# A change to a kernel

A Trainium2 kernel in raw Bass. Each change is traced through the code before it is run; then its result is given, and at the end why.

## The inputs

From the reference program:

~~~python
D_MODEL = 2048
BATCH = 1
SEQ = 256
DEPTH = 2
DEC_BATCH = 8
DEC_SEQ = 8
PAST_LEN = 2048
PAGE_SIZE = 128
N_EVEN = (DEPTH + 1) // 2
N_ODD = DEPTH // 2
NORM_EPS = 1e-5
NEG_INF = -1e30
SSD_INNER = D_MODEL
SSD_HEADDIM = 64
SSD_HEADS = SSD_INNER // SSD_HEADDIM
SSD_GROUPS = 4
SSD_STATE = 128
SSD_CONV = 4
SSD_CHUNK = 128
CONV_CH = SSD_INNER + 2 * SSD_GROUPS * SSD_STATE
SC_DIM = D_MODEL
SC_WIDTH = 3
EV_SPLITS = [SSD_INNER, CONV_CH, SSD_HEADS, SC_DIM, SC_DIM, SC_DIM, SC_DIM]
EV_IN = sum(EV_SPLITS)
EV_MIX = SSD_INNER + SC_DIM
ATT_HEADS = 16
KV_HEADS = 4
HEAD_DIM = 128
Q_PER_KV = ATT_HEADS // KV_HEADS
ATT_Q = ATT_HEADS * HEAD_DIM
ATT_KV = KV_HEADS * HEAD_DIM
ATT_IN = 2 * ATT_Q + 2 * ATT_KV
MOBA_BLOCK = 256
MOBA_TOPK = 3
MOBA_QCHUNK = 16
PAGES_PER_BLOCK = MOBA_BLOCK // PAGE_SIZE
N_MEM = 256
CA_HEADS = 4
CA_HEAD_DIM = 128
CA_W = CA_HEADS * CA_HEAD_DIM
kernel_name = 'hybrid_ssd_shortconv_moba_memxattn_step'
~~~

The reference program's inputs, by name, type and shape:

~~~text
x_prompt: float32 [1, 256, 2048]
x_sample: float32 [8, 8, 2048]
mem_prompt: float32 [1, 256, 2048]
cache_k: float32 [1, 160, 128, 4, 128]
cache_v: float32 [1, 160, 128, 4, 128]
page_table: int32 [8, 16]
state_conv: float32 [1, 8, 3, 3072]
state_ssm: float32 [1, 8, 32, 64, 128]
state_sc: float32 [1, 8, 2, 2048]
cache_mem_k: float32 [2, 8, 256, 4, 128]
cache_mem_v: float32 [2, 8, 256, 4, 128]
norm_mix_w: float32 [2, 2048]
norm_cross_w: float32 [2, 2048]
norm_mem_w: float32 [2, 2048]
final_norm_w: float32 [2048]
ev_w_in: float32 [1, 2048, 13344]
ev_conv_w: float32 [1, 4, 3072]
ev_conv_b: float32 [1, 3072]
ev_dt_bias: float32 [1, 32]
ev_a_log: float32 [1, 32]
ev_d_skip: float32 [1, 32]
ev_norm_w: float32 [1, 2048]
ev_sc_w: float32 [1, 3, 2048]
ev_w_out: float32 [1, 4096, 2048]
od_w_in: float32 [1, 2048, 5120]
od_w_out: float32 [1, 2048, 2048]
ca_w_q: float32 [2, 2048, 1024]
ca_w_kv: float32 [2, 2048, 1024]
ca_w_out: float32 [2, 512, 2048]
~~~

## The kernel

This version passes the check below. Parts that the changes do not touch are left out, as marked.

~~~python
from contextlib import ExitStack, contextmanager
import numpy as np
import concourse.bass as bass
from concourse import mybir
F32 = mybir.dt.float32
F32R = mybir.dt.float32r
I32 = mybir.dt.int32
ACT = mybir.ActivationFunctionType
ALU = mybir.AluOpType
AX = mybir.AxisListType
ds = bass.ds
D = 2048
KC = D // 128
# ... lines 14 to 19 left out
SSD_HEADS, HD, GROUPS, NST = 32, 64, 4, 128
# ... lines 21 to 74 left out
        self.src, self.through = [], []
        self.tile_bank, self.prior = [], []
# ... lines 77 to 85 left out
    def at(self, name, kb, shape, dtype=F32):
        return self.nc.alloc_sbuf_tensor_at(name, shape, dtype, offset=BASE + int(kb * KB))
# ... lines 88 to 101 left out
class Proj:
# ... lines 103 to 166 left out
            for k in ks:
                for w, x in ((hi, rhs(k)[0]), (hi, rhs(k)[1]), (lo, rhs(k)[0])):
                    m = e.nc.tensor.matmul(out, w[:, k, :], x, start=False, stop=k == ks[-1] and w is lo, skip_group_check=True)
            m.then_inc(e.pe_tile, 1)
    def done(self, eng, t):
        eng.wait_ge(self.e.pe_tile, self.tile0 + t + 1)
class MemProj:
    def __init__(self, e, w):
        self.e = e
        self.slot0 = self.tile0 = len(e.tile_bank)
        wv = w.rearrange("(c p) n -> p c n", p=128)
        for i in range(8):
            half, g = divmod(i, 4)
            e.src.append((wv[:, 4 * g:4 * g + 4, 512 * half:512 * half + 512], 512))
            e.through.append(self.tile0 + i + 1)
            e.prior.append(None)
            e.tile_bank.append(2 * half + g % 2)
    def slot(self, pe, i, split):
        e, n, (half, g) = self.e, self.slot0 + i, divmod(i, 4)
        hi, lo = [w[:].rearrange("p (k n) -> p k n", n=512) for w in (e.w_high[n % HI], e.w_low[n % RAW])]
        pe.wait_ge(e.w_hi, n + 1)
        for m in range(2):
            out, cs = e.bank[2 * half + m][:], slice(128 * m, 128 * m + 128)
            for k in range(4):
                for part in range(2):
                    e.nc.tensor.matmul(out, split[part][:, 4 * g + k, cs], hi[:, k, :], start=g == 0 and k == 0 and part == 0,
                                       stop=False, skip_group_check=True)
        pe.wait_ge(e.w_lo, n + 1)
        for m in range(2):
            out, cs = e.bank[2 * half + m][:], slice(128 * m, 128 * m + 128)
            for k in range(4):
                t = e.nc.tensor.matmul(out, split[0][:, 4 * g + k, cs], lo[:, k, :], start=False, stop=g == 3 and k == 3, skip_group_check=True)
        t.then_inc(e.pe_tile, 1)
    def done(self, eng, i):
        eng.wait_ge(self.e.pe_tile, self.tile0 + i + 1)
def columns(w, offs):
    wv = w.rearrange("(c p) n -> p c n", p=128)
    return [wv[:, :, o:o + 128] for o in offs]
def wide_columns(w):
    wv = w.rearrange("(c p) n -> p c n", p=128)
    return [wv[:, :, 512 * j:512 * j + 512] for j in range(4)]
class Chain:
    def __init__(self, sem):
        self.sem, self.n = sem, 0
    def put(self, ins):
        ins.then_inc(self.sem, 1)
        self.n += 1
        return self.n
    def hold(self, eng, n=None):
        eng.wait_ge(self.sem, self.n if n is None else n)
class Fills:
    def __init__(self, e, s, banks):
        self.e, self.s, self.banks = e, s, banks
        self.items, self.nth, self.count = [], [], {"v": 0, "s": 0}
    def add(self, eng, parts, rows, width, out):
        self.items.append((eng, parts, rows, width, out))
        self.count[eng] += 1
        self.nth.append(self.count[eng])
        return len(self.items) - 1
    def out_of(self, eng, f):
        eng.wait_ge(self.s["out_" + self.items[f][0]], self.nth[f])
    def tensor(self, pe, f):
        nb = len(self.banks)
        _, parts, rows, _, _ = self.items[f]
        if f >= nb:
            self.out_of(pe, f - nb)
        for col, src, k, m in parts:
            t = self.e.nc.tensor.transpose(self.e.bank[self.banks[f % nb]][0:m, col:col + k], src, self.e.ident[0:k, 0:k])
        t.then_inc(self.s["turned"], 1)
    def copy(self, eng, f):
        who, _, rows, width, out = self.items[f]
        src = self.e.bank[self.banks[f % len(self.banks)]][0:rows, 0:width]
        if len(out.shape) == 3:
            src = src.rearrange("p (a b) -> p a b", a=out.shape[1])
        eng.wait_ge(self.s["turned"], f + 1)
        if who == "s":
            self.e.nc.scalar.activation(out, src, ACT.Copy).then_inc(self.s["out_s"], 1)
        else:
            self.e.nc.vector.tensor_copy(out, src).then_inc(self.s["out_v"], 1)
class Opening:
# ... lines 247 to 253 stand in the diff
        s = self.s = e.sems("open", self.SEMS)
        self.rows, self.wrows = e.at("vec_rows", 204, [128, 3, 128]), e.at("mem_w_rows", 205.5, [32, 128])
        self.mr = e.at("mem_rows", 84, [128, 2, D])
        self.xr = e.at("x_rows", 124, [128, 3, D])
        self.junk = e.at("squares_out", 16, [128, D])
        self.kvrows = e.at("kv_rows", 148, [128, 2, 2, 512])
        self.mem_split = [e.at("mem_hi", 156, [128, KC, NM], F32R), e.at("mem_lo", 172, [128, KC, NM], F32R)]
        self.memt = e.at("memt", 188, [128, KC, NM])
# ... lines 262 to 268 stand in the diff
        f = self.f = Fills(e, s, (4, 5, 6))
        rows, mr, xr = self.rows, self.mr, self.xr
        self.memw = f.add("s", [(0, self.wrows[:], 32, 128)], 128, 32, e.va[:, VA_MEM:VA_N])
        self.mem = []
        for i in range(KC // 2):
            c = 2 * i
            self.mem.append(f.add("s" if i else "v", [(128 * (2 * a + m), mr[:, m, 128 * (c + a):128 * (c + a) + 128], 128, 128)
                                        for a in range(2) for m in range(2)], 128, 512, self.memt[:, c:c + 2, :]))
        self.vec = [f.add("vsv"[i], [(0, rows[0:n, i, :], n, 128)], 128, n, dst)
                    for i, (n, dst) in enumerate(((VA_MEM, e.va[:, 0:VA_MEM]), (VB_N, e.vb[:]), (VC_N, e.vc[:])))]
        self.x = []
        for c in range(KC):
            cs = slice(128 * c, 128 * c + 128)
            self.x.append(f.add("vs"[c % 2], [(128 * u, xr[:, u, cs], 128, 128) for u in range(3)], 128, T, e.xt[:, c, :]))
        self.hist = []
        for j in range(2):
            c0 = 12 * j
            self.hist.append(f.add("vs"[j], [(24 * (c - c0), self.crows[0:24, 128 * c:128 * c + 128], 24, 128)
                                             for c in range(c0, c0 + 12)], 128, 288, e.tail[:, c0:c0 + 12, 3:27]))
        self.sc_hist = f.add("s", [(16 * c, self.srows[0:16, 128 * c:128 * c + 128], 16, 128) for c in range(KC)], 128, 256,
                             e.sctail[:, :, 2:18])
    def x_of(self, i):
        c0 = sum(n for j, n in self.X_AT.items() if j < i)
        return range(c0, c0 + self.X_AT.get(i, 0))
    def sync(self, sp):
        e, s, d = self.e, self.s, self.e.d
        sp.dma_start(e.const[:], d["c_main"]).then_inc(s["consts_in"], 16)
        mem = d["mem_prompt"][0].rearrange("(t p) n -> p t n", p=128)
        for i in range(4):
            cs = slice(512 * i, 512 * i + 512)
            sp.dma_start(self.mr[:, :, cs], mem[:, :, cs]).then_inc(s[f"mem_in{i}"], 16)
            e.load(sp, i)
        sp.dma_start(self.xr[:, 0:2, :], d["x_prompt"][0].rearrange("(t p) n -> p t n", p=128)).then_inc(s["x_in"], 16)
        sp.dma_start(self.xr[0:64, 2, :], d["x_sample"].rearrange("b t n -> (b t) n")).then_inc(s["x_in"], 16)
    def pool(self, pool):
        e, s, d, f = self.e, self.s, self.e.d, self.f
        vec = [("norm_mix_w", 0, VA_MIX), ("norm_cross_w", 0, VA_CROSS),
               ("final_norm_w", 0, VA_FIN), ("ev_norm_w", 0, VA_EV),
               ("ev_conv_w", 1, VB_CW), ("ev_conv_b", 1, VB_CB), ("ev_sc_w", 2, 0)]
        for name, t, row in vec:
            a = d[name]
            if len(a.shape) > 1:
                a = a.rearrange("a b -> (a b)" if len(a.shape) == 2 else "a b c -> (a b c)")
            n = a.shape[0] // 128
            pool.dma_start(self.rows[row:row + n, t, :], a.rearrange("(r p) -> r p", p=128)).then_inc(s["rows_in"], 16)
        e.nc.gpsimd.memset(self.xr[TSA:128, 2, :], 0.0).then_inc(s["x_pad"], 1)
        w = d["ev_w_in"][0].rearrange("(c p) n -> p c n", p=128)[:, :, OFF_DT:OFF_DT + SSD_HEADS]
        pool.wait_ge(s["x_in"], 32)
        for i in range(2):
            pool.dma_start(self.wdt[i][:], w[:, KC // 2 * i:KC // 2 * i + KC // 2, :]).then_inc(s["dtw_in"], 16)
        def store(layer, half):
            pool.wait_ge(e.bank_free, self.kv[layer].tile0 + 4 * half + 4)
            pool.dma_start(d[("mem_k_o", "mem_v_o")[half]][layer, 0].rearrange("(t p) h n -> p t (h n)", p=128), self.kvrows[:, half]).then_inc(s["stored"], 16)
        store(0, 0)
        store(0, 1)
        pool.wait_ge(s["mem_lo"], 2 * KC)
        pool.dma_start(self.crows[0:24, :], d["state_conv"][0].rearrange("b j n -> (b j) n")).then_inc(s["conv_in"], 16)
        pool.wait_ge(s["x_lo"], KC)
        pool.dma_start(e.spill, e.xt[:].rearrange("p c t -> p (c t)")).then_inc(s["spilled"], 16)
        store(1, 0)
        pool.wait_ge(e.pe_tile, self.kv[1].tile0 + 8)
        pool.dma_start(self.srows[0:16, :], d["state_sc"][0].rearrange("b j n -> (b j) n")).then_inc(s["sc_in"], 16)
        store(1, 1)
    def row_sums(self, pe):
        nc, e = self.e.nc, self.e
        for i, n in enumerate((128, 128, TSA)):
            m = nc.tensor.matmul(e.bank[7][:, 128 * i:128 * i + n], self.ssq[0:n, 2 + i:3 + i].to_broadcast([n, 128]),
                                 e.ident[0:n, 0:n], start=True, stop=True)
        m.then_inc(self.s["sums"], 1)
    def keep_busy(self, pe, n):
        for _ in range(n):
            self.e.nc.tensor.transpose(self.e.bank[7][:, 0:128], self.e.ident, self.e.ident)
    def turn_mem(self, pe, q):
        s, f = self.s, self.f
        pe.wait_ge(s[f"mem_in{q}"], 16)
        for i in (2 * q, 2 * q + 1):
            if i == 3:
                pe.wait_ge(s["mem_hi_v"], 2)
            if i > 3:
                pe.wait_ge(s["mem_hi"], 2 * (i - 3))
            f.tensor(pe, self.mem[i])
    def tensor(self, pe):
        e, s, f, nc = self.e, self.s, self.f, self.e.nc
        pe.wait_ge(s["consts_in"], 16)
        pe.wait_ge(s["memw_in"], 16)
        f.tensor(pe, self.memw)
        self.keep_busy(pe, 10)
        self.turn_mem(pe, 0)
        self.keep_busy(pe, 22)
        self.turn_mem(pe, 1)
        for i in range(16):
            layer, j = divmod(i, 8)
            if layer == 0 and j < 4:
                pe.wait_ge(s["mem_lo"], 4 * j + 4)
            if layer == 1 and j < 4:
                pe.wait_ge(s["mem_lo"], KC + 4 * j + 4)
            if layer and j % 4 == 0:
                pe.wait_ge(e.bank_free, self.kv[0].tile0 + j + 4)
            self.kv[layer].slot(pe, j, self.mem_split)
            if i < 2:
                self.turn_mem(pe, i + 2)
            if i == 2:
                pe.wait_ge(s["rows_in"], 16 * 7)
                for k, v in enumerate(self.vec):
                    pe.wait_ge(s["mem_hi"], 2 * k + 10)
                    f.tensor(pe, v)
# ... lines 375 to 381 stand in the diff
                f.tensor(pe, self.x[c])
            if i == 13:
                pe.wait_ge(s["dtw"], 2)
                pe.wait_ge(s["var"], 1)
                for k in range(KC):
                    f.out_of(pe, self.x[k])
                    c = 32 * (k % 4)
                    m = nc.tensor.matmul(e.bank[7][c:c + 32, 0:T], self.wdts[:, k, :], e.xt[:, k, :], start=k < 4, stop=k >= KC - 4, skip_group_check=True)
                m.then_inc(s["dt_done"], 1)
                pe.wait_ge(s["conv_in"], 16)
                f.tensor(pe, self.hist[0])
            if i == 14:
                pe.wait_ge(s["dt_raw"], 1)
                for u, n in ((0, 128), (1, 128), (2, TSA)):
                    for c in range(4):
                        m = nc.tensor.matmul(e.bank[7][0:n, 32 * u:32 * u + 32], self.dtt[:, 128 * u:128 * u + n], e.ident[:, 32 * c:32 * c + 32],
                                             start=c == 0, stop=c == 3)
                m.then_inc(s["dt_turned"], 1)
                f.tensor(pe, self.hist[1])
    def tensor_late(self, pe, j):
        f, s = self.f, self.s
        if j == 4:
            pe.wait_ge(s["sc_in"], 16)
            f.tensor(pe, self.sc_hist)
    def mem_high(self, act, layer, c):
        e = self.e
        src = self.memt[:, c, :] if layer else e.bank[self.f.banks[self.mem[c // 2] % 3]][:, 256 * (c % 2):256 * (c % 2) + 256]
        e.nc.scalar.activation(self.mem_split[0][:, c, :], src, ACT.Copy,
                               scale=e.va[:, VA_MEM + KC * layer + c:VA_MEM + KC * layer + c + 1]).then_inc(self.s["mem_hi"], 1)
    def mem_scalar(self, act, i):
        act.wait_ge(self.s["turned"], self.mem[i] + 1)
        self.mem_high(act, 0, 2 * i)
        self.mem_high(act, 0, 2 * i + 1)
        self.f.copy(act, self.mem[i])
    def scalar(self, act):
        e, s, f, nc = self.e, self.s, self.f, self.e.nc
        act.dma_start(self.wrows[:], e.d["norm_mem_w"].rearrange("a (r p) -> (a r) p", p=128)).then_inc(s["memw_in"], 16)
        f.copy(act, self.memw)
        f.out_of(act, self.memw)
        self.mem_scalar(act, 1)
        e.high(act, 0)
        self.mem_scalar(act, 2)
        self.mem_scalar(act, 3)
        e.high(act, 1)
        for i in range(16):
            if i < 2:
                self.mem_scalar(act, 2 * i + 4)
                self.mem_scalar(act, 2 * i + 5)
            e.high(act, i + AHEAD)
            if i == 3:
                f.copy(act, self.vec[1])
            if i == 2:
                for m in range(2):
                    if m:
                        act.wait_ge(s["mem_squares"], 1)
                    nc.scalar.activation(self.junk[:], self.mr[:, m, :], ACT.Square, accum_out=self.ssq[:, m:m + 1]).then_inc(s["mem_squares"], 1)
            if i == 3:
                act.wait_ge(s["mem_var"], 1)
                nc.scalar.activation(self.mem_rstd[:], self.mem_rstd[:], ACT.Sqrt).then_inc(s["mem_std"], 1)
            if i == 4:
# ... lines 442 to 462 stand in the diff
                f.out_of(act, self.x[c])
                self.x_high(act, c)
            if i == 15:
                f.copy(act, self.hist[1])
    def x_high(self, act, c):
        e = self.e
        e.nc.scalar.activation(e.a_split[0][:, c, :], e.xt[:, c, :], ACT.Copy,
                               scale=e.va[:, VA_MIX + c:VA_MIX + c + 1]).then_inc(self.s["x_hi"], 1)
    def scalar_late(self, act, j):
        if j == 5:
            self.f.copy(act, self.sc_hist)
    def mem_low(self, dve, layer, c):
        e, s, i = self.e, self.s, c // 2
        if layer == 0 and i == 0:
            dve.wait_ge(s["mem_hi_v"], c + 1)
        else:
            dve.wait_ge(s["mem_hi"], KC * layer + c - 1)
        if layer == 0 and c % 2 == 0:
            self.f.out_of(dve, self.mem[i])
        e.nc.vector.scalar_tensor_tensor(self.mem_split[1][:, c, :], self.memt[:, c, :], e.va[:, VA_MEM + KC * layer + c:VA_MEM + KC * layer + c + 1],
                                         self.mem_split[0][:, c, :].bitcast(F32), ALU.mult, ALU.subtract).then_inc(s["mem_lo"], 1)
    def x_low(self, dve, c):
        e, s = self.e, self.s
        dve.wait_ge(s["x_hi"], c + 1)
        e.nc.vector.scalar_tensor_tensor(e.a_split[1][:, c, :], e.xt[:, c, :], e.va[:, VA_MIX + c:VA_MIX + c + 1],
                                         e.a_split[0][:, c, :].bitcast(F32), ALU.mult, ALU.subtract).then_inc(s["x_lo"], 1)
    def rows_out(self, dve, layer, half):
        e, s = self.e, self.s
        self.kv[layer].done(dve, 4 * half + 3)
        if layer:
            dve.wait_ge(s["stored"], 32)
        for m in range(2):
            for c in range(2):
                cs = slice(256 * c, 256 * c + 256)
                e.nc.vector.tensor_scalar(self.kvrows[:, half, m, cs], e.bank[2 * half + m][:, cs], self.mem_rstd[:, m:m + 1], None,
                                          ALU.mult).then_inc(e.bank_free, 1)
    def vector(self, dve):
        e, s, f, v = self.e, self.s, self.f, self.e.nc.vector
        f.out_of(dve, self.memw)
        dve.wait_ge(s["turned"], self.mem[0] + 1)
        for c in range(2):
            src = e.bank[f.banks[self.mem[0] % 3]][:, 256 * c:256 * c + 256]
            v.tensor_scalar(self.mem_split[0][:, c, :], src, e.va[:, VA_MEM + c:VA_MEM + c + 1], None, ALU.mult).then_inc(s["mem_hi_v"], 1)
        f.copy(dve, self.mem[0])
        for c in range(4):
            self.mem_low(dve, 0, c)
        e.low(dve, 0)
        for c in range(4, 8):
            self.mem_low(dve, 0, c)
        e.low(dve, 1)
        for i in range(16):
            if i < 2:
                for c in range(4 * i + 8, 4 * i + 12):
                    self.mem_low(dve, 0, c)
            e.low(dve, i + AHEAD)
            if i == 2:
                f.copy(dve, self.vec[0])
                f.copy(dve, self.vec[2])
            if i == 2:
                dve.wait_ge(s["mem_squares"], 2)
                v.tensor_scalar(self.mem_rstd[:], self.ssq[:, 0:2], 1.0 / D, EPS, ALU.mult, ALU.add).then_inc(s["mem_var"], 1)
            if i == 4:
                f.out_of(dve, self.vec[0])
# ... lines 526 to 537 stand in the diff
            for c in self.x_of(i):
                if c % 2 == 0:
# ... lines 540 to 549 stand in the diff
                    n = e.va[:, VA_MIX + KC // 2 * k0:VA_MIX + KC // 2 * k0 + KC // 2].unsqueeze(2).to_broadcast([128, KC // 2, SSD_HEADS])
                    v.tensor_tensor(self.wdts[:, k, :], self.wdt[k0][:], n, ALU.mult).then_inc(s["dtw"], 1)
            if i == 14:
                dve.wait_ge(s["dt_done"], 1)
                dve.wait_ge(s["x_r"], 1)
                v.tensor_tensor(self.dtt[:], e.bank[7][:, 0:T], e.r[:], ALU.mult).then_inc(s["dt_raw"], 1)
                f.copy(dve, self.hist[0])
            if i == 15:
                dve.wait_ge(s["dt_turned"], 1)
                v.tensor_copy(e.dt[:, 0:2, :], e.bank[7][:, 0:64].rearrange("p (u h) -> p u h", u=2)).then_inc(s["dt_out"], 1)
                v.tensor_copy(e.dt[0:TSA, 2, :], e.bank[7][0:TSA, 64:96]).then_inc(s["dt_out"], 1)
    def vector_late(self, dve, j):
        if j == 0:
            self.rows_out(dve, 1, 1)
class Conv:
    PAD = CW - 1 + TP + NB * (CW - 1 + TS)
    SEMS = ["zeroed", "hist", "step", "conv_done", "silu_done", "tails"]
    def __init__(self, e, p, opening):
        self.e, self.p, self.o = e, p, opening
        self.s = e.sems("conv", self.SEMS)
        self.pad = [e.at(f"conv_pad{i}", 182 + 1.375 * i, [128, self.PAD]) for i in range(2)]
        self.y = [e.at(f"conv_y{i}", 184.75 + 1.375 * i, [128, self.PAD]) for i in range(2)]
        self.chain = Chain(self.s["step"])
    def by_batch(self, a):
        return a[:, CW - 1 + TP:self.PAD].rearrange("p (b t) -> p b t", b=NB)
    def scalar(self, act, j):
        e, s, o, a = self.e, self.s, self.o, self.e.nc.scalar.activation
        if j < CCH:
            if j == 0:
                o.f.out_of(act, o.hist[0])
                o.f.out_of(act, o.hist[1])
                o.kv[1].done(act, 7)
            if j >= 2:
                act.wait_ge(s["conv_done"], j - 1)
            a(self.by_batch(self.pad[j % 2])[:, :, 0:3], e.tail[:, j, 3:27].rearrange("p (b t) -> p b t", b=NB),
              ACT.Copy).then_inc(s["hist"], 1)
        if j:
            c = j - 1
            act.wait_ge(s["conv_done"], c + 1)
            y, bias, dst = self.y[c % 2], e.vb[:, VB_CB + c:VB_CB + c + 1], e.xbc(c)
            a(dst[:, 0:TP], y[:, 0:TP], ACT.Silu, bias=bias)
            a(dst[:, TP:T].rearrange("p (b t) -> p b t", b=NB), self.by_batch(y)[:, :, 0:TS], ACT.Silu, bias=bias).then_inc(s["silu_done"], 1)
            a(e.tail[:, c, 0:3], self.pad[c % 2][:, TP:TP + 3], ACT.Copy)
            a(e.tail[:, c, 3:27].rearrange("p (b t) -> p b t", b=NB), self.by_batch(self.pad[c % 2])[:, :, TS:TS + 3],
              ACT.Copy).then_inc(s["tails"], 1)
    def vector(self, dve, c):
        e, s, v, p, h = self.e, self.s, self.e.nc.vector, self.p, self.chain
        if c == 0:
            for i in range(2):
                v.memset(self.pad[i][:, 0:CW - 1], 0.0).then_inc(s["zeroed"], 1)
            dve.wait_ge(s["zeroed"], 2)
        pad, y, n = self.pad[c % 2], self.y[c % 2], self.PAD - CW + 1
        p.done(dve, c)
        if c >= 2:
            dve.wait_ge(s["tails"], c - 1)
        h.put(v.tensor_tensor(pad[:, CW - 1:CW - 1 + TP], p.bank(c)[:, 0:TP], e.r[:, 0:TP], ALU.mult))
        v.tensor_tensor(self.by_batch(pad)[:, :, 3:11], p.bank(c)[:, TP:T].rearrange("p (b t) -> p b t", b=NB),
                        e.r[:, TP:T].rearrange("p (b t) -> p b t", b=NB), ALU.mult).then_inc(e.bank_free, 1)
        h.hold(dve)
        dve.wait_ge(e.bank_free, p.tile0 + c + 1)
        dve.wait_ge(s["hist"], c + 1)
        if c >= 2:
            dve.wait_ge(s["silu_done"], c - 1)
        for k in range(CW):
            wk = e.vb[:, VB_CW + k * CCH + c:VB_CW + k * CCH + c + 1]
            if k == 0:
                h.put(v.tensor_scalar(y[:, 0:n], pad[:, 0:n], wk, None, ALU.mult))
            elif k < CW - 1:
                h.hold(dve)
                h.put(v.scalar_tensor_tensor(y[:, 0:n], pad[:, k:k + n], wk, y[:, 0:n], ALU.mult, ALU.add))
            else:
                h.hold(dve)
                v.scalar_tensor_tensor(y[:, 0:n], pad[:, k:k + n], wk, y[:, 0:n], ALU.mult, ALU.add).then_inc(s["conv_done"], 1)
class ShortConv:
    PAD = SCW - 1 + TP + NB * (SCW - 1 + TS)
    SEMS = ["zeroed", "hist", "step", "conv_done", "tails", "gate", "made"]
    def __init__(self, e, p, opening):
        self.e, self.p, self.o = e, p, opening
        self.s = e.sems("sc", self.SEMS)
        self.t1 = e.at("sc_c", 182, [128, T])
# ... lines 630 to 664 left out
    def vector(self, dve, t):
# ... lines 666 to 673 left out
        p.done(dve, t)
# ... lines 675 to 712 left out
class Scan:
# ... lines 714 to 720 left out
    def __init__(self, e, opening, conv):
# ... lines 722 to 727 left out
        H3 = [128, 3, SSD_HEADS]
# ... lines 729 to 733 left out
        self.head = e.at("head_rows", 203.6875, [128, 2, SSD_HEADS])
# ... lines 735 to 738 left out
        self.tot8 = e.at("batch_totals", 194.75, [SSD_HEADS, NB])
        self.sel = e.at("sel3", 194.875, [96, SSD_HEADS])
        self.spm, self.onesr = e.at("sums_by_head", 195.5, [96, 8, 128], F32R), e.at("ones_r", 199.5, [96, 128], F32R)
        self.drow = e.at("d_skip_row", 195.125, [128, SSD_HEADS])
# ... lines 743 to 771 left out
    def pool_early(self, pool):
        s, d = self.s, self.e.d
        pool.wait_ge(self.o.s["turned"], self.o.hist[1] + 1)
        pool.dma_start(self.head[:, 0, :], d["ev_dt_bias"][0:1, :].partition_broadcast(128)).then_inc(s["heads_in"], 16)
        pool.dma_start(self.head[:, 1, :], d["ev_a_log"][0:1, :].partition_broadcast(128)).then_inc(s["heads_in"], 16)
# ... lines 777 to 820 left out
    def scalar_early(self, act, j):
        e, s, a = self.e, self.s, self.e.nc.scalar.activation
        if j == 1:
            act.wait_ge(s["heads_in"], 48)
            a(self.head[:, 1, :], self.head[:, 1, :], ACT.Exp).then_inc(s["exp_a"], 1)
# ... lines 826 to 845 left out
    def vector_early(self, dve, j):
        e, s, v, h = self.e, self.s, self.e.nc.vector, self.chain
        x, u, q, w = self.x, self.u, self.q, self.w
        bias = self.head[:, 0:1, :].to_broadcast([128, 3, SSD_HEADS])
# ... lines 850 to 852 left out
        if j == 1:
# ... lines 854 to 861 left out
            for k in range(2):
                h.put(v.tensor_copy(self.dhp[64 * k:64 * k + 64, :], self.drow[64 * k:64 * k + 64, k:SSD_HEADS:2]))
# ... lines 864 to 878 left out
        if j == 8:
# ... lines 880 to 883 left out
            v.scalar_tensor_tensor(self.a, e.dt, -1.0, self.head[:, 1:2, :].to_broadcast([128, 3, SSD_HEADS]),
# ... lines 885 to 1116 left out
class Gate:
# ... lines 1118 to 1153 left out
    def vector(self, dve, c):
        e, s, v, p = self.e, self.s, self.e.nc.vector, self.p
        z = self.z[c % 2]
        p.done(dve, c)
# ... lines 1158 to 1253 left out
class Residual:
# ... lines 1255 to 1263 left out
    def vector(self, dve, t):
        e, p = self.e, self.p
        p.done(dve, t)
# ... lines 1267 to 1307 left out
def program(e, kv, p_xbc, p_sc, p_z, p_evs, p_evy, later_layers):
    nc = e.nc
    o = Opening(e, kv)
# ... lines 1311 to 1321 left out
    with nc.Block() as block:
# ... lines 1323 to 1379 left out
        def _(act):
# ... lines 1381 to 1404 left out
            for j in range(KC):
# ... lines 1406 to 1410 left out
                if j == 0:
                    p_z.done(act, KC - 1)
# ... lines 1413 to 1416 left out
            for j in range(KC + 1):
                if j < KC:
                    e.high(act, m + j + AHEAD)
                if j == 1:
                    p_evs.done(act, KC - 1)
# ... lines 1422 to 1507 left out
class Cross:
# ... lines 1509 to 1550 left out
        for b, at in enumerate((18, 18, 19, 19, 20, 20, 21, 22)):
# ... lines 1552 to 1688 left out
    def prompt_exps(self, act, h):
        s = self.s
        act.wait_ge(s["p_max"], h + 1)
        if h:
            self.turned(act, ("pT", h - 1, 0))
        for r in range(2):
            m = self.e.nc.scalar.activation(self.p_[:, r, :], self.e.bank[self.PS][:, 256 * r:256 * r + 256], ACT.Exp, bias=self.nm1[:, r:r + 1],
                                            accum_out=self.den1[:, r:r + 1])
        m.then_inc(s["p_exped"], 1)
# ... lines 1698 to 1728 left out
    def evacuate(self, dve, t):
        e, v = self.e, self.e.nc.vector
        self.p.done(dve, t)
# ... lines 1732 to 1787 left out
    def tensor_program(self, pe):
        p, po, rin = self.p, self.po, self.rin
        for j in range(8):
            parts = p.parts(pe, j, rin.rhs, rin.ready if j == 0 else None)
            for qi in range(4):
                weave(pe, parts, list(self.steps(4 * j + qi)), self.tensor)
# ... lines 1794 to 1807 left out
    def scalar_program(self, act):
        e, po, rin, res, m, last = self.e, self.po, self.rin, self.res, self.p.slot0, len(self.e.src)
        for j in range(8):
            for qi in range(4):
                qr = 4 * j + qi
                if qi == 1:
                    if j == 1:
                        rin.norm_scalar(act)
                    if 2 <= j < 6:
                        self.prompt_exps(act, j - 2)
# ... lines 1818 to 1824 left out
                if qi == 2 and m + j + AHEAD < last:
# ... lines 1826 to 1828 left out
                if qi == 3 and j >= 5:
# ... lines 1830 to 1843 left out
    def vector_program(self, dve):
        e, po, rin, res, m, last = self.e, self.po, self.rin, self.res, self.p.slot0, len(self.e.src)
        self.zero(dve)
        for j in range(8):
            for qi in range(4):
                qr = 4 * j + qi
                if qi == 0:
# ... lines 1851 to 1859 left out
                if qi == 2 and 2 <= j < 6:
# ... lines 1861 to 1866 left out
                if qi == 2 and j >= 5:
                    self.gate_vector(dve, j - 5)
                if qi == 3:
# ... lines 1870 to 1895 left out
class Moba:
# ... lines 1897 to 1902 left out
    def __init__(self, e, p_in, p_out, res_in):
# ... lines 1904 to 1906 left out
        ring = e.sems("moba", [f"{k}_in{i}" for k in "kv" for i in range(4)])
        self.k_in, self.v_in = [[ring[f"{k}_in{i}"] for i in range(4)] for k in "kv"]
# ... lines 1909 to 1946 left out
    def head(self, j):
        return [j - 11] if 11 <= j < 19 else [j - 15] if 23 <= j < 31 else []
    def heads_by(self, qr):
        return sum(len(self.head(j)) for j in range(len(self.order)) if 4 * j < qr)
    def owns_by(self, qr):
        return sum(self.BASE0 + self.PERIOD * U + 11 < qr for U in range(8))
    def steps(self, qr):
        j, qi = divmod(qr, 4)
        if qi == 1 and j and 16 <= self.order[j - 1] < 24:
# ... lines 1956 to 1977 left out
        if qi == 0:
            for h in self.head(j - 1):
                yield "pT", h, 0
            for h in self.head(j):
                yield "pS", h, 0
        if qi == 2:
            for h in self.head(j - 1):
# ... lines 1985 to 2064 left out
    def tensor(self, pe, step):
# ... lines 2066 to 2139 left out
        if kind == "pS":
# ... lines 2141 to 2144 left out
            owns = self.owns_by(4 * next(j for j in range(len(self.order)) if h in self.head(j)))
# ... lines 2146 to 2220 left out
    def prompt_exps(self, act, h):
        s = self.s
        act.wait_ge(s["p_max"], h + 1)
        for r, c, n in ((0, 0, 128), (1, 128, 256)):
            x = self.p1[:, c:c + n]
            m = self.e.nc.scalar.activation(x, x, ACT.Exp, bias=self.nm1[:, r:r + 1], accum_out=self.den2[:, r:r + 1])
        m.then_inc(s["p_exped"], 1)
# ... lines 2228 to 2274 left out
    def evacuate(self, dve, j):
        e, s, v, p = self.e, self.s, self.e.nc.vector, self.p
        n = self.order[j]
        p.done(dve, j)
# ... lines 2279 to 2330 left out
            dve.wait_ge(s["own_scores"], U + 1)
            if U:
                self.turned(dve, ("T", U - 1, 4))
            v.tensor_tensor(self.pp_own[:], e.bank[self.PR][:, 128:128 + TSA], self.own[:, U, :], ALU.add).then_inc(s["own_biased"], 1)
            dve.wait_ge(s["own_biased"], U + 1)
            h.put(v.tensor_reduce(self.top[:, NBLK:NBLK + 1], self.pp_own[:], AX.X, ALU.max))
            return
        n = 4 * U + a
        b2 = lambda x: x.rearrange("p (b k) -> p b k", b=2)
        bank, p = e.bank[self.SC], self.pp[n % self.CHUNKS][:]
        dve.wait_ge(s["scores"], n + 1)
        if n >= self.CHUNKS:
            self.turned(dve, ("T", (n - self.CHUNKS) // 4, (n - self.CHUNKS) % 4))
        if a == 0 and U:
            dve.wait_ge(s["biases"], U)
        h.put(v.tensor_reduce(self.gate[:, 2 * a:2 * a + 2], b2(bank[:]), AX.X, ALU.add))
        v.scalar_tensor_tensor(b2(p), self.keys[:].unsqueeze(1).to_broadcast([128, 2, BLK]), self.unit[:, U // 4:U // 4 + 1], b2(bank[:]),
                               ALU.mult, ALU.add).then_inc(s["biased"], 1)
        dve.wait_ge(s["biased"], n + 1)
        h.put(v.tensor_reduce(self.top[:, 2 * a:2 * a + 2], b2(p), AX.X, ALU.max))
    def inverse(self, dve, U):
        s, v, h = self.s, self.e.nc.vector, self.chain
        dve.wait_ge(s["exped"], 9 * U + 9)
        if U:
            dve.wait_ge(s["o_rows"], U)
        h.put(v.tensor_reduce(self.den1[:], self.den[:], AX.X, ALU.add))
        h.hold(dve)
        v.reciprocal(self.rec[:], self.den1[:]).then_inc(s["recips"], 1)
    def unit_out(self, dve, U):
        e, s, v = self.e, self.s, self.e.nc.vector
        dve.wait_ge(s["recips"], U + 1)
        dve.wait_ge(s["o_ready"], U + 1)
        if U:
            self.turned(dve, ("OT", U - 1, 0))
        v.tensor_scalar(self.orows[:], e.bank[self.MI][:, 0:128], self.rec[:], None, ALU.mult).then_inc(s["o_rows"], 1)
    def prompt_scored(self, dve, h):
        e, s, v = self.e, self.s, self.e.nc.vector
        dve.wait_ge(s["p_scores"], h + 1)
        if h:
            self.turned(dve, ("pT", h - 1, 0))
        slope = e.const[:, C_SLOPE + h:C_SLOPE + h + 1]
        bank = e.bank[self.PR]
        v.scalar_tensor_tensor(self.p1[:, 0:128], self.dist[:, 0, 0:128], slope, bank[:, 0:128], ALU.mult, ALU.add)
        v.scalar_tensor_tensor(self.p1[:, 128:384], self.dist[:, 1, :], slope, bank[:, 256:512], ALU.mult, ALU.add).then_inc(s["p_biased"], 1)
        dve.wait_ge(s["p_biased"], h + 1)
        if h:
            dve.wait_ge(s["p_exped"], h)
        v.tensor_reduce(self.nm1[:, 0:1], self.p1[:, 0:128], AX.X, ALU.max, negate=True)
        v.tensor_reduce(self.nm1[:, 1:2], self.p1[:, 128:384], AX.X, ALU.max, negate=True).then_inc(s["p_max"], 1)
    def prompt_normed(self, dve, h):
        s, v = self.s, self.e.nc.vector
        dve.wait_ge(s["p_exped"], h + 1)
        v.reciprocal(self.rec1[:], self.den2[:]).then_inc(s["p_recip"], 1)
        dve.wait_ge(s["p_recip"], h + 1)
        for r, c, n in ((0, 0, 128), (1, 128, 256)):
            x = self.p1[:, c:c + n]
            m = v.tensor_scalar(x, x, self.rec1[:, r:r + 1], None, ALU.mult)
        m.then_inc(s["p_probs"], 1)
    def tensor_program(self, pe):
        p, po, rin, n = self.p, self.po, self.rin, len(self.order)
        for j in range(n):
            parts = p.parts(pe, j, rin.rhs, rin.ready if j == 0 else None)
            for qi in range(4):
                weave(pe, parts, list(self.steps(4 * j + qi)), self.tensor)
            for _ in parts:
                pass
            if j == 0:
                rin.norm_tensor(pe)
        early, late = list(range(self.TAIL)), list(range(self.TAIL, AH))
        pe.wait_ge(self.s["g_lo"], self.TAIL + 1)
        po.begin(pe, [0], early, self.rhs)
        pe.wait_ge(self.s["g_lo"], AH + 1)
        po.end(pe, [0], late, self.rhs)
        for j in range(1, KC):
            po.tile(pe, j, self.rhs)
    def scalar_program(self, act):
        e, rin, res, m, n = self.e, self.rin, self.res, self.p.slot0, len(self.order)
        for j in range(n):
            for qi in range(4):
                qr = 4 * j + qi
# ... lines 2411 to 2422 stand in the diff
                    self.exps(act, U, (4, 5, 6, 7))
                if qi == 1 and j > 24:
                    self.gate_scalar(act, j - 25)
                if qi == 3:
                    e.high(act, m + j + AHEAD)
                if qi == (3 if j < n - 1 else 1) and j >= 35:
                    for h in range(3 * (j - 35), min(3 * (j - 34), 14)):
                        self.split_scalar(act, h)
                if qi == 2 and j == n - 1:
                    self.split_scalar(act, AH)
        for j in range(KC + 1):
            if j == 0:
                self.gate_scalar(act, 15)
                self.split_scalar(act, 14)
                self.split_scalar(act, 15)
            if j < KC and m + n + j + AHEAD < len(e.src):
                e.high(act, m + n + j + AHEAD)
            if j:
                res.scalar(act, j - 1)
    def vector_program(self, dve):
        e, rin, res, m, n = self.e, self.rin, self.res, self.p.slot0, len(self.order)
        for j in range(n):
            for qi in range(4):
                qr = 4 * j + qi
                if qi == 0:
                    if j == 1:
                        rin.norm_var(dve)
                        rin.norm_vector(dve)
                    if j:
                        self.evacuate(dve, j - 1)
                if qi == 1 and j:
                    e.low(dve, m + j - 1 + AHEAD)
                for U in self.rel(qr, 1):
                    self.gather(dve, U)
                for U in self.rel(qr, 31):
                    self.unit_out(dve, U)
                for U in self.rel(qr, 20):
                    self.inverse(dve, U)
                if qi == 2:
                    for h in self.head(j):
                        self.prompt_normed(dve, h)
                for step in self.steps(qr):
                    if step[0] == "S":
                        self.scored(dve, step[1], step[2])
                    if step[0] == "pS":
                        self.prompt_scored(dve, step[1])
                for U in self.rel(qr, 11):
                    self.biases(dve, U)
                if qi == 3:
                    if j > 24:
                        self.gate_vector(dve, j - 25)
                    if j >= 36:
                        for h in range(3 * (j - 36), 3 * (j - 35)):
                            self.split_vector(dve, h, h + 1)
                    if j == n - 1:
                        self.split_vector(dve, 12, 13)
                        self.split_vector(dve, 13, 14)
                        self.split_vector(dve, AH, 15)
                if qi == 1 and j == n - 1:
                    self.samples_vector(dve)
        for j in range(KC + 1):
            if j == 0:
                self.evacuate(dve, n - 1)
                self.split_vector(dve, 14, 16)
                self.gate_vector(dve, 15)
                self.split_vector(dve, 15, 17)
                e.low(dve, m + n - 1 + AHEAD)
                dve.wait_ge(self.s["xt_in"], 16)
            else:
                res.vector(dve, j - 1)
            if j < KC and m + n + j + AHEAD < len(e.src):
                e.low(dve, m + n + j + AHEAD)
            if j:
                res.vector_split(dve, j - 1)
class Final:
    SEMS = ["w_in", "cleared", "turned", "squared", "out", "tail_sq", "tail_add", "sums", "parts", "pre", "table", "var", "std", "recip",
            "done_v", "done_s"]
    BANKS, SUMS = (1, 2, 3), (4, 0)
    TURN_AFTER = {5: (0, 1, 2), 6: (3,), 8: (4, 5, 6), 9: (7,), 12: (8, 9, 10), 13: (11,), 15: (12, 13)}
    OUT_AFTER = {6: 0, 9: 1, 13: 2}
# ... lines 2503 to 2632 left out
def build(nc, d):
    e = Trunk(nc, d)
    with ExitStack() as ctx:
# ... lines 2636 to 2652 left out
        e.dt = e.at("dt", 200, [128, 3, SSD_HEADS])[:]
# ... lines 2654 to 2660 left out
        kv = [MemProj(e, d["ca_w_kv"][l]) for l in range(2)]
# ... lines 2662 to 2679 left out
        program(e, kv, p_xbc, p_sc, p_z, p_evs, p_evy, later_layers)
_OUTS = [("y_prompt_o", (1, TP, D)), ("y_sample_o", (NB, TS, D)),
         ("k_prompt_o", (1, 1, TP, KVH, DH)), ("v_prompt_o", (1, 1, TP, KVH, DH)),
         ("conv_prompt_o", (1, 1, CW - 1, CONV_CH)), ("ssm_prompt_o", (1, 1, SSD_HEADS, HD, NST)),
# ... lines 2684 to 2686 left out
         ("conv_sample_o", (1, NB, CW - 1, CONV_CH)), ("ssm_sample_o", (1, NB, SSD_HEADS, HD, NST)),
# ... lines 2688 to 2702 left out
~~~

## The check

Each version is built for the chip and then run in the instruction-level simulator with its race detector on. The run must end, and the outputs must be finite and agree with the reference within bounds. A version can fail by a data race, a semaphore race, a deadlock, NaN or inf, wrong values, a read of memory that it has not written, or a refusal by the build. The simulator fills memory that was never written with NaN and refuses most reads of bytes that still belong to an earlier tile.

## Change 1, to the kernel above

~~~diff
--- before.py
+++ after.py
@@ -247,7 +247,8 @@
     SEMS = ["consts_in", "memw_in", "rows_in", "mem_in0", "mem_in1", "mem_in2", "mem_in3", "x_in", "x_pad", "turned", "out_v", "out_s", "mem_hi_v", "mem_hi",
             "mem_lo", "x_hi", "x_lo", "mem_squares", "x_squares", "mem_var", "mem_std", "sums", "var", "std", "mem_r", "x_r", "dtw_in", "dtw",
             "dt_done", "dt_raw", "dt_turned", "dt_out", "conv_in", "sc_in", "stored", "spilled"]
-    X_AT = {4: 1, 5: 1, 6: 1, 7: 1, 8: 1, 9: 3, 10: 3, 11: 3, 12: 2}
+    X_AT = {4: 2, 5: 1, 6: 1, 7: 1, 8: 2, 9: 2, 10: 2, 11: 3, 12: 2}
+    MEM_AT, SQUARES_AT = {5: 0, 7: 1, 8: 2, 9: 3}, {4: 0, 6: 1, 10: 2}
     def __init__(self, e, kv):
         self.e, self.kv = e, kv
         nc = e.nc
@@ -262,7 +263,7 @@
         self.ssq = e.at("row_squares", 27.75, [128, 5])
         self.mem_rstd = e.at("mem_rstd", 26.5, [128, 2])
         self.wdt = [e.at(f"w_dt{i}", kb, [128, KC // 2, SSD_HEADS]) for i, kb in enumerate((24, 206))]
-        self.wdts = e.at("w_dt_scaled", 126, [128, KC, SSD_HEADS])
+        self.wdts = e.at("w_dt_scaled", 201.5, [128, KC, SSD_HEADS])
         self.dtt = e.at("dt_rows", 130, [128, T])
         self.crows = e.at("conv_rows", 188, [24, CONV_CH])
         self.srows = e.at("sc_rows", 174, [16, D])
@@ -375,7 +376,7 @@
             if i == 4:
                 pe.wait_ge(s["x_in"], 32)
                 pe.wait_ge(s["x_pad"], 1)
-            if i == 8:
+            if i == 11:
                 pe.wait_ge(s["x_squares"], 3)
                 self.row_sums(pe)
             for c in self.x_of(i):
@@ -442,21 +443,20 @@
                 act.wait_ge(s["mem_squares"], 2)
                 act.wait_ge(s["x_in"], 32)
                 f.out_of(act, self.vec[0])
-            if 5 <= i < 9:
-                self.kv[0].done(act, i - 1)
-                for c in range(4 * (i - 5), 4 * (i - 5) + 4):
+            if i in self.MEM_AT:
+                q = self.MEM_AT[i]
+                self.kv[0].done(act, q + 4)
+                for c in range(4 * q, 4 * q + 4):
                     self.mem_high(act, 1, c)
-            if 5 <= i < 8:
-                u = i - 5
+            if i in self.SQUARES_AT:
+                u = self.SQUARES_AT[i]
                 n = 128 if u < 2 else TSA
                 if u:
                     act.wait_ge(s["x_squares"], u)
                 nc.scalar.activation(self.junk[0:n, :], self.xr[0:n, u, :], ACT.Square, accum_out=self.ssq[0:n, 2 + u:3 + u]).then_inc(s["x_squares"], 1)
-            if i == 10:
+            if i == 12:
                 act.wait_ge(s["var"], 1)
                 nc.scalar.activation(e.r[:], e.r[:], ACT.Sqrt).then_inc(s["std"], 1)
-            if i == 9:
-                act.wait_ge(s["x_squares"], 3)
             for c in self.x_of(i):
                 if c % 2:
                     f.copy(act, self.x[c])
@@ -526,12 +526,12 @@
                 dve.wait_ge(s["mem_std"], 1)
                 v.reciprocal(self.mem_rstd[:], self.mem_rstd[:]).then_inc(s["mem_r"], 1)
                 dve.wait_ge(s["mem_r"], 1)
-            if i in (5, 9, 13):
-                self.rows_out(dve, *{5: (0, 0), 9: (0, 1), 13: (1, 0)}[i])
-            if 5 <= i < 9:
-                for c in range(4 * (i - 5), 4 * (i - 5) + 4):
+            if i in (6, 10, 14):
+                self.rows_out(dve, *{6: (0, 0), 10: (0, 1), 14: (1, 0)}[i])
+            if i in self.MEM_AT:
+                for c in range(4 * self.MEM_AT[i], 4 * self.MEM_AT[i] + 4):
                     self.mem_low(dve, 1, c)
-            if i == 9:
+            if i == 12:
                 dve.wait_ge(s["sums"], 1)
                 v.tensor_scalar(e.r[:], e.bank[7][:, 0:T], 1.0 / D, EPS, ALU.mult, ALU.add).then_inc(s["var"], 1)
                 dve.wait_ge(s["x_squares"], 3)
@@ -540,10 +540,10 @@
                     f.copy(dve, self.x[c])
             for c in self.x_of(i):
                 self.x_low(dve, c)
-            if i == 11:
+            if i == 13:
                 dve.wait_ge(s["std"], 1)
                 v.reciprocal(e.r[:], e.r[:]).then_inc(s["x_r"], 1)
-            if i == 12:
+            if i == 10:
                 dve.wait_ge(s["dtw_in"], 32)
                 for k0 in range(2):
                     k = slice(KC // 2 * k0, KC // 2 * k0 + KC // 2)
@@ -2411,12 +2411,13 @@
                 if qi == 1:
                     if j == 1:
                         rin.norm_scalar(act)
-                    for h in self.head(j):
-                        self.prompt_exps(act, h)
                 if qr == 48:
                     act.wait_ge(self.s["spilled"], 16)
                 for step in self.steps(qr):
                     self.scalar(act, step)
+                if qi == 1:
+                    for h in self.head(j):
+                        self.prompt_exps(act, h)
                 for U in self.rel(qr, 13):
                     self.exps(act, U, (NBLK, 0, 1, 2, 3))
                 for U in self.rel(qr, 14):
~~~

### Trace

1. Hunks in order.
   - `X_AT` changes per-trip counts. `MEM_AT` and `SQUARES_AT` are new tables.
   - `wdts` moves from 126 to 201.5 KB ([128,16,32] F32, 2 KB).
   - PE `row_sums` (bank 7, `sums`) moves from i=8 to i=11.
   - ACT: layer-1 `mem_high` at i=5,7,8,9; squares into `junk`, `ssq` at i=4,6,10; Sqrt of `e.r` at i=12; the i=9 wait on `x_squares` 3 is removed.
   - DVE: `rows_out` at 6,10,14; `mem_low` by `MEM_AT`; the `sums`/`var` block, with its wait on `x_squares` 3, from 9 to 12; reciprocal of `e.r` to 13; `wdts` from 12 to 10.
   - Moba ACT: `prompt_exps` goes after the steps of the same qi=1.

2. `X_AT` sums to 2+1+1+1+2+2+2+3+2 = 16. Chunks: i=4: 0,1; 5: 2; 6: 3; 7: 4; 8: 5,6; 9: 7,8; 10: 9,10; 11: 11,12,13; 12: 14,15. Each is visited once. Even chunks are copied by DVE, odd by ACT. At i=4, ACT copies x[1] and `x_high(0)` waits for DVE's x[0], which DVE copies before its `x_low(0)`. No cycle.

3. Does `wdts` at 201.5..203.5 KB hit live data? `memt` is 188..204, so it covers `memt` chunks 13 to 15. The writes come at DVE i=10, and the last `memt` reads are layer 1, c=15, at i=9. `mem_low(1,15)` waits `mem_hi` >= 16+15-1 = 30. ACT makes 14 increments in layer 0 (c=2..15) and 16 in layer 1, so 30 means every ACT read is complete. DVE's own reads precede, and `x_low(8)`'s wait on `x_hi` 9 covers them, since ACT waits for DVE's later x[8] copy before `x_high(8)`. `crows` ends at 200, `dt` at 200.375, `head` starts at 203.6875, `vec_rows` at 204. Those close; trunk buffers in omitted lines are not placed here. `dtw_in` 32 and `va` (copied at i=2, held at i=4) precede the multiply.

4. Layer-1 memory scaling: q=0..3 at i=5,7,8,9 waits `kv[0].done(q+4)`, the last reader of chunks 4q..4q+3. PE at i=8..11 wants `mem_lo` 20, 24, 28, 32, produced at DVE trips 5, 7, 8, 9. No cycle.

5. `rows_out`: PE i=8 waits `bank_free` tile0+4, given at DVE i=6 after done(3). PE i=12 waits tile0+8, given at DVE i=10 after done(7). `rows_out(1,0)` at 14 waits `stored` 32, and Pool's two stores need only those eight releases. `conv_in`, needed by PE at i=13, comes after these stores and `mem_lo` 32, before the `x_lo` wait. Closed.

6. Bank 7 and `e.r`: PE i=11 waits `x_squares` 3, given by ACT i=10. DVE i=12 waits `sums` and gives `var`. ACT i=12 waits `var` and gives `std`. DVE i=13 gives `x_r`, and DVE i=14 waits `x_r`. PE's dt matmuls at 13 wait `var`, which covers DVE's bank 7 read. No cycle, and no bank conflict.

7. Squares: u=0 at i=4 follows the waits `mem_squares` 2 and `x_in` 32. u=1 waits `x_squares` 1 and u=2 waits 2. So this code orders successive writes of `junk` on one engine by semaphore.

8. What did the removed ACT wait protect? It stood at i=9 just before x copies of chunks 5 and up. ACT then runs `f.copy` (writes `e.xt[:, c, :]`) and `x_high` (reads `e.xt`, writes `a_split[0]`). Neither reads `ssq`. The only things the squares write are `junk` (16..24 KB) and `ssq`. The wait has a purpose only if later x chunks share bytes with `junk`. DVE holds a matching wait on `x_squares` 3 directly before its copies from i=9 on.

9. Does the visible layout fit? `e.xt` is 16 × 1.25 = 20 KB; `wdt[0]` sits at 24 KB, where `junk` ends. An `xt` at 4..24 KB puts chunk 9 at 15.25..16.5, the first to touch `junk`. Chunks 0 to 4, copied before the old wait, would lie clear. The allocation line of `e.xt` is left out, so this is inferred.

10. With that layout, run i=10. ACT issues Square u=2, writing `junk[0:64]` over 16..24 KB, then `f.copy` of x[9] with only `turned` waited. PE turned x[9] after DVE's x[6], which says nothing of the square. The two ACT writes then overlap at 16..16.5 KB with no semaphore between them.

11. On DVE at i=10, x[10] is copied to 16.5..17.75 KB. Its waits are `turned` for x[10], and PE's x[10] follows ACT's x[7] from i=9. `x_low(8)` waits `x_hi` 9, also from ACT i=9. `rows_out(0,1)` waits kv tile 7 only. DVE's wait on `x_squares` 3 now stands at i=12. Nothing orders the DVE copy with ACT's square at i=10, and chunks 9 to 11 can be affected on either engine. The PE wait at i=11 orders only chunks turned after it.

12. `dtt` at 130 in `xr` is written at DVE i=14 after `dt_done`; PE's x transposes precede that and `x_squares` 3 is held at i=12. Closed.

13. Moba: `prompt_exps(h)` waits `p_max` from DVE's qi=0 `pS`. Its consumers are `prompt_normed` at qi=2 and `pT` at the next qi=0. Moving it behind the qi=1 steps leaves it ahead of both; printed steps at qi=1 show no dependence on `p_exped`. Closed as far as the lines go.

14. Weighing: counts, bank 7, `memt` reuse and the waits in both phases hold. The remaining fault is the removed ACT wait and delayed DVE wait while square u=2 now runs at i=10, beside copies of x[9] and x[10]. It depends on `xt` sharing 16..24 KB with `junk`, which the old waits and offsets suggest without proving. The forecast is an unordered pair of writes there, reported as a data race before wrong values are compared.

Verdict before the run: it fails with a data race (chance of passing: 40 in 100).

### Result

The version failed with a data race.

~~~text
RaceCondition: Single-core race (core 0)
WRITE(xt_53) without proper synchronization with prior op WRITE(squares_out_80) which is Activation instruction #72, but this WRITE is only synchronized with Activation instructions through #68.
Prior Instruction I-24770 : ACT Activation wait:S[open_x_squares]>=2 out=[dt.float32@squares_out_80_set:[[2048, 64], [1, 2048]], dt.float32@row_squares_85_set+4:[[5, 64], [1, 1]]] in=[dt.float32@x_rows_79_set+4096:[[6144, 64], [1, 2048]], 0, 1, 0] func=ActivationFunctionType.Square  update:S[open_x_squares]++1
Current Instruction I-24772 : ACT Activation wait:S[open_turned]>=22 out=[dt.float32@xt_53_set+2880:[[5120, 128], [1, 320]]] in=[dt.float32@bank4_set:[[512, 128], [1, 320]], 0, 1, 0] func=ActivationFunctionType.Copy  update:S[open_out_s]++1
~~~

## Trying a fix

Steps 10 and 11 found this fault. The prior write is Square u=2 into `squares_out`, with its `x_squares` wait of 2; the current write is x[9], element offset 2880 = 9 × 320, waiting only on `turned` 22. DVE's x[10] needs the same order.

~~~diff
--- before.py
+++ after.py
@@ -455,4 +455,6 @@
                     act.wait_ge(s["x_squares"], u)
                 nc.scalar.activation(self.junk[0:n, :], self.xr[0:n, u, :], ACT.Square, accum_out=self.ssq[0:n, 2 + u:3 + u]).then_inc(s["x_squares"], 1)
+            if i == 10:
+                act.wait_ge(s["x_squares"], 3)
             if i == 12:
                 act.wait_ge(s["var"], 1)
@@ -535,4 +537,5 @@
                 dve.wait_ge(s["sums"], 1)
                 v.tensor_scalar(e.r[:], e.bank[7][:, 0:T], 1.0 / D, EPS, ALU.mult, ALU.add).then_inc(s["var"], 1)
+            if i == 10:
                 dve.wait_ge(s["x_squares"], 3)
             for c in self.x_of(i):
~~~

Both engines now hold `x_squares` 3 at i=10 before copying x[9] and x[10], so every chunk from 9 on follows the last square. ACT issues that square before its wait, and DVE's `rows_out(0, 1)` precedes the DVE wait, so no cycle appears. The count of three is unchanged. The remaining risk is a fault hidden behind the first: `wdts` against a left-out buffer, or the moved `prompt_exps`. Neither shows in the printed lines. Chance of passing: 85 in 100.

The patched version passed the check.

The run bears out the cause: ACT's wait on `x_squares` 3 at i=10 orders the reported pair, which lies on ACT alone, and DVE's wait orders the x[10] copy. They cure the fault within the check; the patched version was not run on a chip. DVE's wait was not tested apart from ACT's, so the pass does not prove its need alone. The patch puts the x[9] and x[10] copies after Square u=2 and keeps the rest of the new schedule.

## Why change 1 failed

The message shows the rule of the check: off TensorE, a write must be ordered by a wait or an explicit drain, directly or through another engine, after an earlier write of the same bytes, even when one engine issues both. In the passing kernel the last square was at i = 7, and both engines waited for all three at i = 9, before copying chunk 5 and later ones.

For the ACT pair alone, the Trainium skill gives ScalarE a strict FIFO queue, so harm there is unclear. The Trainium skill's architecture page calls unsynced access by two engines a real hazard, so the square could overwrite x[10] on a chip (not run).

The trace in hindsight. The forecast was right, and step 10 decided it. Step 11 has one false statement: "chunks 9 to 11 can be affected". x[11] is turned at PE i=11, after `pe.wait_ge(s["x_squares"], 3)`, and its copy waits for that turn, so only 9 and 10 are exposed. Step 8's "only if" goes beyond the printed lines: `x_high` also writes `a_split[0]`, whose place is left out, and the squares also read `xr`. Step 9 inferred the left-out `xt` placement; the message settles that the two buffers overlap, though not the 4 KB start. Steps 3 and 13 rested partly on left-out lines; the patched version keeps both moves and the check accepts them. The message does not name the DVE x[10] exposure of step 11, and the patched version does not have it.

To carry over. When work on a scratch buffer is moved to a later trip, see that every later access that reuses those bytes is still ordered after its completion, by a wait or an explicit drain, directly or through another engine, and recount which chunks each trip then writes.
